# A change to a kernel

A Trainium2 kernel in raw Bass. Each change is traced through the code before it is run; then its result is given, and at the end why.

## The inputs

From the reference program:

~~~python
D_MODEL = 1024
BATCH = 1
SEQ = 512
DEPTH = 1
NSA_HEADS = 16
NSA_KV_GROUPS = 4
NSA_Q_PER_GROUP = NSA_HEADS // NSA_KV_GROUPS
NSA_HEAD_DIM = 64
CMP_BLOCK = 32
CMP_STRIDE = 16
CMP_HIDDEN = 4 * NSA_HEAD_DIM
SEL_BLOCK = 64
SEL_TOPK = 8
WINDOW = 512
Q_BLOCK = 64
SSM_D_INNER = 2 * D_MODEL
SSM_HEAD_DIM = 64
SSM_HEADS = SSM_D_INNER // SSM_HEAD_DIM
SSM_GROUPS = 4
SSM_STATE = 128
SSM_CONV = 4
SSM_CHUNK = 128
FFN_HIDDEN = 2816
FFN_CONV = 3
Q_W = NSA_HEADS * NSA_HEAD_DIM
KV_W = NSA_KV_GROUPS * NSA_HEAD_DIM
NSA_GATE_W = 3 * NSA_HEADS
SSM_BC_W = SSM_GROUPS * SSM_STATE
SSM_XBC_W = SSM_D_INNER + 2 * SSM_BC_W
IN_SIZES = (Q_W, KV_W, KV_W, KV_W, KV_W, KV_W, KV_W, NSA_GATE_W, SSM_D_INNER, SSM_XBC_W, SSM_HEADS, D_MODEL, D_MODEL)
IN_W = Q_W + 6 * KV_W + NSA_GATE_W + SSM_D_INNER + SSM_XBC_W + SSM_HEADS + 2 * D_MODEL
EPS = 1e-6
NEG_INF = -1e30
kernel_name = 'hybrid_nsa_ssd_convglu_block'
~~~

The reference program's inputs, by name, type and shape:

~~~text
x: float32 [1, 512, 1024]
norm1_w: float32 [1, 1024]
w_in: float32 [1, 1024, 9808]
nsa_q_gain: float32 [1, 64]
nsa_k_gain: float32 [1, 3, 64]
cmp_pe_k: float32 [1, 32, 64]
cmp_pe_v: float32 [1, 32, 64]
cmp_wk1: float32 [1, 2048, 256]
cmp_wk2: float32 [1, 256, 64]
cmp_wv1: float32 [1, 2048, 256]
cmp_wv2: float32 [1, 256, 64]
ssm_conv_w: float32 [1, 4, 3072]
ssm_conv_b: float32 [1, 3072]
ssm_dt_bias: float32 [1, 32]
ssm_a_log: float32 [1, 32]
ssm_d: float32 [1, 32]
ssm_norm_w: float32 [1, 2048]
w_proj_a: float32 [1, 1024, 1024]
w_proj_b: float32 [1, 2048, 1024]
w_out: float32 [1, 1024, 1024]
norm2_w: float32 [1, 1024]
ffn_w_up: float32 [1, 1024, 5632]
ffn_conv_w: float32 [1, 3, 5632]
ffn_conv_b: float32 [1, 5632]
ffn_w_down: float32 [1, 2816, 1024]
~~~

## The kernel

This version passes the check below. Parts that the changes do not touch are left out, as marked.

~~~python
from contextlib import ExitStack
import concourse.bass as bass
from concourse import mybir
F32 = mybir.dt.float32
F32R = mybir.dt.float32r
I32 = mybir.dt.int32
ALU = mybir.AluOpType
ACT = mybir.ActivationFunctionType
AX = mybir.AxisListType
ds = bass.ds
P = 128
T = 512
NT = T // P
D = 1024
KD = D // P
G = 4
R = 4
DH = 64
# ... lines 19 to 29 left out
C_Q, C_KC, C_VC, C_KS, C_VS, C_KW, C_VW = 0, 1024, 1280, 1536, 1792, 2048, 2304
# ... lines 31 to 37 left out
GROUP_BLOCKS = 14
GATE_BLOCKS = 2 * KD
EARLY_GATES = 8
U_GRP = B_GRP = PRE_BLOCKS
# ... lines 42 to 47 left out
OB, OC, OQ, OZ, OX = 0, 1, 2, 6, 10
# ... lines 49 to 53 left out
    before = [v for v in range(u) if slot_of(v) == slot_of(u)]
# ... lines 55 to 65 left out
def program(nc, io, out, spill):
    with ExitStack() as ctx:
# ... lines 68 to 123 left out
        cw1 = [sb(f"cw1_{i}", [P, 16, 256], c=pre) for i in range(2)]
        cw2 = [sb(f"cw2_{i}", [P, 2, DH], c=pre) for i in range(2)]
# ... lines 126 to 199 left out
        tb = [bank("t0"), bank("t1")]
# ... lines 201 to 205 left out
        p_loaded, c_loaded, cst_ready, pe_added = (sem(n) for n in ("p_loaded", "c_loaded", "cst_ready", "pe_added"))
# ... lines 207 to 219 left out
        s_fill, s_rel, c_sub, c_exp, pc_ready = (sem(n) for n in (
            "s_fill", "s_rel", "c_sub", "c_exp", "pc_ready"))
# ... lines 222 to 243 left out
        K_BACK, K_CS, K_Y, K_CMP, K_XZ, K_BT, K_ST, K_YO = 0, 4, 5, 17, 43, 47, 49, 52
        K_UNIT = [9, 13, 19, 23, 27, 31, 35, 39]
        def tau_of(g, k):
            if g == 0:
                return TP + k - (4 if k >= K_Y + 4 else 0)
            return TP + g * TG - 4 + (k - K_Y if g == G else k)
# ... lines 250 to 262 left out
        def x_unit(g, q):
            if q >= 4:
                return U_GRP + GROUP_BLOCKS * g + (OB, OC)[q - 4]
            return X0_UNITS[q] if g == 0 else U_GRP + GROUP_BLOCKS * (g - 1) + OX + q
        def wide(t):
            return t[:, :, :].rearrange("p (a b) n -> p a (b n)", a=2)
        def rows_of(slot):
            cw, fw = io["ssm_conv_w"][0], io["ffn_conv_w"][0]
            return [((CW, cw.rearrange("w (b p) -> (w b) p", p=P), 96),
                     (CB_, io["ssm_conv_b"].rearrange("l (b p) -> (l b) p", p=P), 24)),
                    ((FW01, fw[0:2].rearrange("w (b p) -> (w b) p", p=P), 88),
                     (PEK, io["cmp_pe_k"][0].rearrange("(k a) d -> k (a d)", a=2), 16),
                     (PEV, io["cmp_pe_v"][0].rearrange("(k a) d -> k (a d)", a=2), 16)),
                    ((N1, io["norm1_w"].rearrange("l (b p) -> (l b) p", p=P), 8),
                     (N2, io["norm2_w"].rearrange("l (b p) -> (l b) p", p=P), 8),
                     (SN, io["ssm_norm_w"].rearrange("l (b p) -> (l b) p", p=P), 16),
                     (FW2, fw[2:3].rearrange("w (b p) -> (w b) p", p=P), 44),
                     (FBI, io["ffn_conv_b"].rearrange("l (b p) -> (l b) p", p=P), 44))][slot]
# ... lines 281 to 291 left out
        def w_in_cols(c, n=P):
            return io["w_in"][0, :, c:c + n] if isinstance(c, int) else io["w_in"][0, :, ds(c, n)]
        @block.sync
        def _(sp):
            def load(u, parts):
                if u >= 2:
                    sp.wait_ge(w_lo, u - 1)
                for dst, src in parts:
                    sp.dma_start(dst, src).then_inc(w_loaded[u % 2], 16)
            def halves(u, w):
                v, dst = w.rearrange("(k p) n -> p k n", p=P), wraw[u % 2]
                load(u, [(dst[:, 0:4, :], v[:, 0:4, :]), (dst[:, 4:8, :], v[:, 4:8, :])])
# ... lines 304 to 307 left out
            x_v = io["x"][0].rearrange("(i p) d -> p i d", p=P)
            for i in range(NT):
                sp.dma_start(xt[:, i, :], x_v[:, i, :]).then_inc(x_loaded[i], 16)
            sides(0, w_in_cols(C_GATE, 48), 48, w_in_cols(C_DT, 80), 80)
            halves(1, w_in_cols(C_KC))
            sp.wait_ge(prow_zero, 1)
            for slot in range(2):
                for r0, src, n in rows_of(slot):
                    sp.dma_start(prow[r0:r0 + n, slot, :], src).then_inc(p_loaded, 16)
            for half in range(2):
                cols = slice(DH * half, DH * (half + 1))
                sp.dma_start(prow[QG:QG + 1, 0, cols], io["nsa_q_gain"]).then_inc(p_loaded, 16)
                sp.dma_start(prow[KG:KG + 3, 0, cols], io["nsa_k_gain"][0]).then_inc(p_loaded, 16)
            for q, name in enumerate(("ssm_dt_bias", "ssm_a_log")):
                sp.dma_start(drow[:, q, :], io[name].broadcast_to((P, SH))).then_inc(p_loaded, 16)
# ... lines 323 to 334 stand in the diff
                k, v = ((C_KS, C_VS), (C_KW, C_VW))[b - 2]
                sides(u, w_in_cols(g * DH + k, DH), DH, w_in_cols(g * DH + v, DH), DH)
            def x_in(u, g, q):
                halves(u, w_in_cols(g * 512 + (C_X + P * q)))
            def gate_unit(s):
# ... lines 340 to 345 stand in the diff
            for q in range(1, 4):
                x_in(9 + q, 0, q)
            for g in range(G):
                u0 = U_GRP + GROUP_BLOCKS * g
                halves(u0 + OB, w_in_cols(g * P + C_B))
                halves(u0 + OC, w_in_cols(g * P + C_C))
                for b in range(4):
                    if g < G - 1:
                        qkv(u0 + OQ + b, g + 1, b)
                    else:
                        halves(u0 + OQ + b, w_in_cols(b * P + C_GA))
                for b in range(4):
                    halves(u0 + OZ + b, w_in_cols(g * 512 + (C_Z + P * b)))
                for q in range(4):
                    if g < G - 1:
                        x_in(u0 + OX + q, g + 1, q)
                    else:
                        halves(u0 + OX + q, w_in_cols((4 + q) * P + C_GA))
            for s in range(EARLY_GATES, EARLY_GATES + 5):
                gate_unit(s)
            def y_rows(i):
                sp.dma_start(yT[1][:, 4 * i:4 * i + 4, :].bitcast(F32),
                             spill[4 * i:4 * i + 4].rearrange("k p t -> p k t")).then_inc(y_loaded[i], 16)
            sp.wait_ge(bar[0], 3)
            for i in range(2):
                sp.wait_ge(o_stored[i], 16 * (G + 1))
            sp.wait_ge(z_stored, 64 * (G + 1))
# ... lines 373 to 378 left out
            for m in range(KD):
                for q in range(3):
                    if m == 0 and q == 1:
                        y_rows(5)
                    w = (io["w_proj_a"], io["w_proj_b"], io["w_proj_b"])[q][0, D * (q // 2):D * (q // 2 + 1), :]
                    halves(m * 3 + (U_MRG + q), w[:, m * P:(m + 1) * P])
# ... lines 385 to 387 left out
            def out_unit(q):
                wide_load(U_OUT + q, io["w_out"][0], q % 4, q // 4)
# ... lines 390 to 392 left out
            sp.wait_ge(bar[1], 3)
            for i in range(NT):
                sp.dma_start(xres[:, i, :], x_v[:, i, :]).then_inc(xr_loaded, 16)
# ... lines 396 to 399 left out
            for j in range(FB):
                for q in range(2):
                    halves(j * 2 + (U_UP + q), io["ffn_w_up"][0, :, j * P + F * q:j * P + F * q + P])
            out_v = out[0].rearrange("(i p) d -> p i d", p=P)
            def store(n):
                h, i = n // NT, n % NT
                sp.wait_ge(o_ready, n + 1)
                sp.dma_start(out_v[:, i, D // 2 * h:D // 2 * (h + 1)], otile[i][:, :]).then_inc(out_done[i], 16)
            for q in range(FB):
                wide_load(U_DN + q, io["ffn_w_down"][0], q % (FB // 2), q // (FB // 2))
# ... lines 410 to 413 left out
            for i in range(NT):
                sp.wait_ge(out_done[i], 32)
        CONSTS = 7
        @block.gpsimd
        def _(pool):
# ... lines 419 to 447 left out
            pool.wait_ge(c_loaded, 80)
            for g in range(G):
# ... lines 450 to 465 left out
                if g < G - 1:
# ... lines 467 to 470 left out
                    pool.wait_ge(t_fill, tau_of(g, K_YO + 1) + 1)
# ... lines 472 to 474 left out
        def _(pe):
# ... lines 476 to 478 left out
            def transposes(tau, par, pieces):
# ... lines 480 to 484 left out
            def ktile(par, slot, kk, movs, k, last):
                hi, lo = movs[0][:, k, :], movs[1][:, k, :]
                w, wl = whi[slot][:, kk, :], wlo[slot][:, kk, :]
                nc.tensor.matmul(gb[par][:, :], w, hi, start=k == 0, stop=False)
                nc.tensor.matmul(gb[par][:, :], w, lo, start=False, stop=False)
                return nc.tensor.matmul(gb[par][:, :], wl, hi, start=False, stop=last)
            def gemm(B, par, units, movs, between=None, rows_ready=(0, 0)):
# ... lines 492 to 494 left out
                for q, (u, n) in enumerate(units):
# ... lines 496 to 498 left out
                    for kk in range(n):
                        if between and k in between:
                            between[k]()
                        ins = ktile(par, slot_of(u), kk, movs, k, k == total - 1)
                        k += 1
                    ins.then_inc(mm_done, 1)
            def backs(e, g):
                tau = tau_of(g, K_BACK + e)
                par = tau % 2
                pe.wait_ge(tokn_ready, g * 4 + (e + 1))
                transposes(tau, par, [(tb[par][:, P * i:P * (i + 1)], tokn[e][:, i, :]) for i in range(NT)])
            def half_pair(u, h, between=None):
# ... lines 511 to 514 left out
                for t in range(2):
                    cols = slice(P * (2 * h + t), P * (2 * h + t + 1))
                    out_ = gb[u % 2][:, 256 * t:256 * (t + 1)].rearrange("p (a n) -> p a n", a=2)
                    for k in range(KD):
                        if between and (8 * t + k) % 2 == 0 and (8 * t + k) // 2 in between:
                            between[(8 * t + k) // 2]()
# ... lines 521 to 525 left out
            def start():
                def columns(k, tiles):
# ... lines 528 to 531 left out
                    for i in tiles:
                        last = nc.tensor.transpose(xT_banks[k][:, P * i:P * (i + 1)], xt[:, i, P * k:P * (k + 1)],
                                                   ident[:, :])
                    if NT - 1 in tiles:
                        last.then_inc(xT_fill, 1)
                for tiles in ((0, 1), (2, 3)):
                    for i in tiles:
                        pe.wait_ge(xn_ready[i], 1)
                    for k in range(KD - 1):
                        columns(k, tiles)
# ... lines 542 to 553 left out
            def block_of(u, between=None):
                gemm(u, u % 2, [(u, 8)], hT, between)
            pe.wait_ge(const_ready, CONSTS)
            pe.wait_ge(n_loaded, 16 * 5)
            transposes(0, 0, [(tb[0][:, 0:P], prow[:, 2, :])])
            start()
            pe.wait_ge(g_rel, 1)
            transposes(1, 1, [(tb[1][:, P * i:P * (i + 1)], small[:, P * i:P * (i + 1)]) for i in range(NT)])
            for b in range(2, 5):
                block_of(b)
# ... lines 564 to 570 stand in the diff
                    src = (cst, cst2)[k // 8][q]
                    ins = nc.tensor.matmul(tb[0][0:NW, 256 * q:256 * (q + 1)],
                                           src[:, :, :].rearrange("p g n -> p (g n)")[:, k:k + 8 * NW - 7:8],
                                           cw1[q][:, k, :], start=k == 0, stop=k == 15)
            ins.then_inc(t_fill, 1)
            block_of(7)
            def hid_back():
                pe.wait_ge(hid_ready, 1)
                fill(3)
# ... lines 580 to 584 left out
            def second():
                pe.wait_ge(t_rel, 4)
                fill(4)
                for q in range(2):
                    for gg in range(G):
                        for m in range(2):
                            o = (q * G + gg) * DH
                            ins = nc.tensor.matmul(tb[0][0:NC, o:o + DH], hid[:, 2 * q + m, 32 * gg:32 * gg + NC],
                                                   cw2[q][:, m, :], start=m == 0, stop=m == 1)
# ... lines 594 to 598 left out
            for q, w in enumerate((tri_le, gt, ones)):
                ins = nc.tensor.matmul(tb[1][:, P * q:P * (q + 1)].rearrange("p (i h) -> p i h", i=NT), w[:, :],
                                       adt[:, :, :], start=True, stop=True)
            ins.then_inc(t_fill, 1)
            block_of(10)
            block_of(11)
            pe.wait_ge(kc_ready, 1)
            fill(6)
            for gg in range(G):
# ... lines 608 to 614 stand in the diff
                    return tau, tau % 2
                u0 = U_GRP + GROUP_BLOCKS * g
                def comp_scores(tiles):
                    pe.wait_ge(gcopy_ready, g + 1)
                    pe.wait_ge(r_lo, g * 6 + 8)
                    tau, par = T_(K_CS)
                    if tiles[0]:
                        fill(tau)
                    for i in tiles:
                        for r in range(R):
                            o = (i % 2 * R + r) * 64
                            ins = nc.tensor.matmul((tb[par] if i >= 2 else ob)[:, o:o + 64], qs[r][:, P * i:P * (i + 1)],
                                                   kcg[:, :, :].rearrange("p a c -> p (a c)"), start=True, stop=True)
                    if tiles[0]:
# ... lines 629 to 631 left out
                def scores(n):
                    r, br = n // 2, n % 2
                    for q, (bk, tiles) in enumerate(((s0, (3,)), (s1, (2,)), (s2, (1, 0)))):
                        if n:
                            pe.wait_ge(s_rel, g * SG + (3 * (n - 1) + q + 1))
                        for i in tiles:
# ... lines 638 to 643 left out
                def weighted_values(n):
# ... lines 645 to 650 left out
                    for j in range(NT):
                        pe.wait_ge(t_rel, tau_of(g, K_UNIT[n] + j) + 1)
# ... lines 653 to 657 left out
                    if br:
                        pe.wait_ge(vcg_ready, g + 1)
                        pe.wait_ge(t_rel, tau_of(g, K_CMP + 1) + 1)
# ... lines 661 to 663 left out
                    ins.then_inc(pv_done, 1)
                def first_scores():
                    pe.wait_ge(r_lo, g * 6 + 5)
                    pe.wait_ge(pc_copied, 1)
                    scores(0)
                def y_transposes(gy, bs):
                    pe.wait_ge(yn_ready, gy * 4 + 4)
                    for b in bs:
                        tau = tau_of(gy + 1, K_Y + b)
# ... lines 673 to 679 stand in the diff
                    r, br = n // 2, n % 2
                    if 0 < n < 7:
                        scores(n + 1)
                    def comp_transposes():
                        pe.wait_ge(pc_ready, g + 1)
                        for q in range(2):
                            tau, par = T_(K_CMP + q)
                            transposes(tau, par, [(tb[par][:, P * i:P * (i + 1)],
                                                   cs[:, 2 * q + i, :, :].rearrange("p r c -> p (r c)"))
                                                  for i in range(2)])
                    def p_transposes(js):
                        pe.wait_ge(p_ready, g * 8 + (n + 1))
                        for j in js:
                            tau, par = T_(K_UNIT[n] + j)
                            transposes(tau, par, [(tb[par][:, P * (i - j):P * (i - j + 1)],
                                                   prob[n % 2][:, off[i] + P * j:off[i] + P * (j + 1)])
                                                  for i in range(j, NT)])
                    at = {0: (2, 5), 7: (5, 7)}.get(n, (3, 6))
# ... lines 698 to 703 stand in the diff
                    if u in PAIRS or u - 1 in PAIRS:
                        half_pair(u, n % 2, between)
                    else:
                        block_of(u, between)
                def xz_transposes(c):
                    pe.wait_ge(xc_ready, g * 2 + 1)
                    tau, par = T_(K_XZ + c)
                    transposes(tau, par, [(tb[par][:, P * b:P * (b + 1)], xcx[:, b, P * c:P * (c + 1)])
                                          for b in range(4)])
                block_of(u0 + OX, {2: lambda: weighted_values(7), 3: lambda: xz_transposes(0), 4: lambda: xz_transposes(1),
# ... lines 714 to 725 left out
                for q in range(2):
                    tau, par = T_(K_BT + q)
                    transposes(tau, par, [(tb[par][:, P * c:P * (c + 1)], xbc[:, 0, P * (2 * q + c):P * (2 * q + c + 1)])
# ... lines 729 to 733 left out
                def states(c):
                    tau, par = T_(K_ST + c)
                    pe.wait_ge(t_rel, tau_of(g, K_BT + 1) + 1)
                    pe.wait_ge(xdt_ready, g * 4 + (c + 2))
                    fill(tau)
                    nc.tensor.matmul(tb[par][:, :], Bt[:, c, :], xdt2[:, c, :], start=True, stop=True).then_inc(t_fill, 1)
                block_of(u0 + OX + 1, {1: lambda: seg(0), 2: lambda: states(0), 3: lambda: seg(1), 4: lambda: states(1),
                                       6: lambda: states(2)})
                def step(k):
                    c = k // 2
                    yb = (ob, s0)[c % 2]
                    if k == 0:
                        pe.wait_ge(o_fold, g * R + R)
                    if k == 2:
                        pe.wait_ge(s_rel, g * SG + SG)
                    if k >= 4 and k % 2 == 0:
                        pe.wait_ge(yz_ready, g * 4 + (c - 1))
                    pe.wait_ge(m_ready, g * 8 + (k + 1))
                    for h in range(4):
                        e = 4 * (k % 2) + h
                        ins = nc.tensor.matmul(yb[:, DH * e:DH * (e + 1)], Ldec[k % 2][:, h, :],
                                               xdt[:, c, DH * e:DH * (e + 1)], start=e == 0, stop=e == SE - 1)
                    ins.then_inc(ymm, 1)
                    if k < 6:
                        seg(k + 2)
                    if k % 2 == 1 and k < 7:
                        cc = c + 1
                        tau, par = T_(K_YO + c)
                        pe.wait_ge(state_ready, g * 3 + cc)
                        fill(tau)
# ... lines 764 to 775 stand in the diff
            pe.drain().then_inc(bar[0], 1)
            ya = [y[:, 0:8, :] for y in yT]
            yb_ = [y[:, 8:24, :] for y in yT]
            for b in range(2, GATE_BLOCKS - EARLY_GATES):
                block_of(U_GAT + b)
            for m2 in range(KD // 2):
                for j in range(2):
                    def U(q):
                        return m2 * 6 + (U_MRG + 3 * j + q), 8
# ... lines 785 to 850 left out
        def _(act):
# ... lines 852 to 887 left out
            nc.scalar.activation(spt[5][:, 0, :], drow[:, 1, :], ACT.Exp).then_inc(ea_log, 1)
# ... lines 889 to 904 left out
            def evac_x(g, q):
                u = x_unit(g, q)
                act.wait_ge(mm_done, u + 1)
                if g:
                    act.wait_ge(conv_done, 6 * g)
                nc.scalar.activation(raw_tile(q), gb[u % 2][:, :], ACT.Copy).then_inc(g_rel, 1)
                hi(u + 3)
# ... lines 912 to 938 left out
            nc.scalar.activation(spt[1][:, :, :], spt[1][:, :, :], ACT.Exp).then_inc(sp_exp, 1)
# ... lines 940 to 948 left out
            evac_x(0, 0)
# ... lines 950 to 957 left out
            nc.scalar.activation(dec[:, :, :, :].rearrange("p q i h -> p (q i h)"), tb[1][:, 0:384], ACT.Exp).then_inc(t_rel, 1)
            evac_x(0, 1)
            evac_x(0, 2)
# ... lines 961 to 984 left out
            def y_back_out(g):
                act.wait_ge(t_rel, tau_of(g + 1, K_Y))
                for b in range(4):
                    tau = tau_of(g + 1, K_Y + b)
# ... lines 989 to 999 left out
            for g in range(G):
                u0 = U_GRP + GROUP_BLOCKS * g
                def T_(k):
                    tau = tau_of(g, k)
                    return tau, tau % 2
# ... lines 1005 to 1008 left out
                def evac_z(n):
                    u, h, half = u0 + OQ + n, n % 2, n // 2 - 2
# ... lines 1011 to 1014 left out
                def evac_mid(n):
                    if n == 0:
                        act.wait_ge(v_lo, g * 2 + 2)
                    if n >= 4:
                        evac_z(n)
                    elif g < G - 1:
                        evac_tokens(u0 + OQ + n, n % 2, n >= 2)
                    else:
                        evac_gate(u0 + OQ + n, gate_tile(n))
                def evac_late(q):
                    if g < G - 1:
                        evac_x(g + 1, q)
# ... lines 1027 to 1035 stand in the diff
                                             scale=pcol[:, 0, gain:gain + 1]).then_inc(r_hi, 1)
                    else:
                        r = 0 if e == 0 else 2
# ... lines 1039 to 1046 stand in the diff
                if g == 0:
                    head_bias(0, 0)
                heads_high(2)
                heads_high(3)
                evac_x(g, 4)
                if g == 0:
                    value_high(0)
                    value_high(1)
                    comp_bias(0)
# ... lines 1056 to 1065 left out
                def exps(n, tiles=(3, 2, 1, 0)):
                    for i in tiles:
                        act.wait_ge(s_rel, g * SG + (3 * n + {3: 0, 2: 1, 1: 2, 0: 2}[i] + 1))
                        o, w = off[i], P * (i + 1)
                        nc.scalar.activation(prob[n % 2][:, o:o + w], sneg[n % 2][:, o:o + w], ACT.Exp, scale=-1.0,
# ... lines 1071 to 1074 left out
                        act.wait_ge(adt_split, 1)
                    if k >= 2:
                        act.wait_ge(seg_fill, g * 8 + (k - 1))
                    for h in range(4):
                        e = g * SE + 4 * (k % 2) + h
                        ins_ = nc.scalar.activation(amask_lo[k % 2][:, h, :], tri_le[:, :], ACT.Copy,
                                                    scale=adtr[:, 1, k // 2, e:e + 1].bitcast(F32))
                    ins_.then_inc(am_lo, 1)
                exps(0)
# ... lines 1084 to 1093 stand in the diff
                        nc.scalar.activation(xcx[:, :, :], xcx[:, :, :], ACT.Silu).then_inc(xc_ready, 1)
                    if n in (2, 4, 6):
                        out_half(n // 2 - 1)
                    if n == 5:
                        o_out(0)
                    if n % 2 == 0 and 0 < n < 6:
                        head_bias(g, n // 2 + 1)
                    for j in range(NT):
                        tau, par = T_(K_UNIT[n] + j)
                        w = P * (NT - j)
                        t_wait(tau)
                        if n > 0 and j == 0:
                            act.wait_ge(pv_done, g * 8 + n)
# ... lines 1107 to 1112 stand in the diff
                            t_wait(tau)
                            nc.scalar.activation(pcT[0][:, 256 * q:256 * (q + 1)], tb[par][:, 0:256], ACT.Copy).then_inc(pcT_hi, 1)
                    if n == 0:
                        exps(1)
                    elif n < 7:
                        exps(n + 1, (1, 0))
                    if n < 6:
                        first_tap(g, CONVS[n])
                    evac_mid(n)
                    if n == 2 and g < G - 1:
                        comp_bias(g + 1)
                act.wait_ge(g_rel, u0 + OX)
# ... lines 1125 to 1129 left out
                for c in range(NT):
                    tau, par = T_(K_XZ + c)
                    t_wait(tau)
                    if c == 2:
                        t_wait(tau_of(g, K_XZ + 3))
                    nc.scalar.activation(xd[c], tb[par][:, :], ACT.Copy).then_inc(t_rel, 1)
# ... lines 1136 to 1138 left out
                act.wait_ge(t_rel, tau_of(g, K_BT))
                for q in range(2):
                    tau, par = T_(K_BT + q)
                    t_wait(tau)
                    nc.scalar.activation(Bt[:, 2 * q:2 * q + 2, :].rearrange("p c n -> p (c n)"), tb[par][:, 0:256],
                                         ACT.Copy).then_inc(t_rel, 1)
                def seg_e(k):
# ... lines 1146 to 1148 left out
                    nc.scalar.activation(Ldec[k % 2][:, :, :].rearrange("p h n -> p (h n)"), (s1, s2)[k % 2][:, :],
                                         ACT.Exp).then_inc(seg_exp, 1)
# ... lines 1151 to 1153 left out
                for c in range(3):
                    if c == 1:
                        seg_e(1)
                    tau, par = T_(K_ST + c)
                    t_wait(tau)
                    dst = state[:, 0, :] if c == 0 else stc[:, c - 1, :]
                    nc.scalar.activation(dst, tb[par][:, :], ACT.Copy).then_inc(t_rel, 1)
                am_low(2)
                am_low(3)
                evac_late(1)
                for k in range(8):
                    if k < 6:
                        seg_e(k + 2)
                    if k < 4:
                        am_low(k + 4)
# ... lines 1169 to 1174 stand in the diff
                        evac_late(2)
            y_square(G - 1, 3)
            evac_late(3)
            y_scale(G - 1)
            act.wait_ge(z_stored, 64 * G)
            y_back_out(G - 1)
            for b in range(2):
                evac_gate(U_GAT + b, gate_tile(EARLY_GATES + b))
            act.drain().then_inc(bar[0], 1)
# ... lines 1184 to 1216 left out
            def x1_square(n):
                h, i = n // NT, n % NT
                act.wait_ge(x1_ready, n + 1)
                if n >= 2:
                    act.wait_ge(x1_sumsq, n - 1)
                nc.scalar.activation(u_c[n % 2][:, :], x1[:, i, D // 2 * h:D // 2 * (h + 1)], ACT.Square,
                                     accum_out=xss[:, h, i:i + 1]).then_inc(x1_sumsq, 1)
# ... lines 1224 to 1227 left out
            for q in range(KD):
                if q < KD - 1:
                    hi(U_OUT + q + 3)
                if q == 5:
                    x1_square(0)
                    x1_square(1)
                    h2_high(0)
                    h2_high(1)
                if q == 6:
                    x1_square(2)
# ... lines 1238 to 1248 stand in the diff
            def silu_gate(j):
                act.wait_ge(u_conv, j * 2 + 2)
                nc.scalar.activation(u_c[0][:, :], u_c[0][:, :], ACT.Silu).then_inc(silu_u, 1)
            def a_round(j):
                act.wait_ge(a_ready, j + 1)
                dst = aT[0][:, j, :] if isinstance(j, int) else aT[0][:, ds(j, 1), :].rearrange("p a t -> p (a t)")
                nc.scalar.activation(dst, u_a[:, :], ACT.Copy).then_inc(a_hi, 1)
            for j in range(1, FB):
                hi(j * 2 + (U_UP + 2))
# ... lines 1258 to 1265 left out
        def _(dve):
# ... lines 1267 to 1290 left out
            def lo(u):
                dve.wait_ge(w_hi, u + 1)
                V.tensor_tensor(wlo[slot_of(u)][:, :, :], wraw[u % 2][:, :, :], whi[slot_of(u)][:, :, :].bitcast(F32),
                                ALU.subtract).then_inc(w_lo, 1)
# ... lines 1295 to 1419 left out
            dve.wait_ge(c_loaded, 80)
# ... lines 1421 to 1438 left out
            def value_low(g, br):
                dve.wait_ge(v_hi, g * 2 + (br + 1))
                V.tensor_tensor(vst[:, br, :, 1, :], tokq[:, 2 + br, :, DH:P], vst[:, br, :, 0, :].bitcast(F32),
                                ALU.subtract).then_inc(v_lo, 1)
            for g in range(G):
                u0 = U_GRP + GROUP_BLOCKS * g
                def T_(k):
                    return tau_of(g, k)
                def rel(k):
# ... lines 1448 to 1456 stand in the diff
                                               t_[rows, :].bitcast(F32), ALU.mult, ALU.subtract).then_inc(r_lo, 1)
                    dve.wait_ge(r_lo, g * 6 + (4 if e == 0 else 8))
                    dve.sem_inc(t_rel, 1)
                def k_lo(e):
                    dve.wait_ge(r_hi, g * 6 + (e + 2))
                    gain = HEADS[e][1]
                    V.scalar_tensor_tensor(kll[e - 1][:, :], tb[T_(K_BACK + e) % 2][:, :], pcol[:, 0, gain:gain + 1],
# ... lines 1464 to 1470 stand in the diff
                q_lo(3, 2)
                def ttr(n):
                    r = n // 2
                    dve.wait_ge(hb_ready, g * R + r + 1)
                    for q, (bk, tiles) in enumerate(((s0, (3,)), (s1, (2,)), (s2, (1, 0)))):
                        dve.wait_ge(s_fill, g * SG + (3 * n + q + 1))
                        for i in tiles:
                            o, w = 256 if i == 0 else 0, P * (i + 1)
# ... lines 1479 to 1487 left out
                lo(u0 + 2)
# ... lines 1489 to 1491 left out
                for half in range(2):
                    if half:
                        dve.wait_ge(t_fill, T_(K_CS) + 1)
                    part = (ob, tb[T_(K_CS) % 2])[half][:, :].rearrange("p (n a c) -> p n a c", a=2, c=32)
                    rows = slice(8 * half, 8 * half + 8)
                    seq.done(V.tensor_tensor(cs3[:, rows, :], part[:, :, 0, 0:NC], cb3[:, rows, :], ALU.add))
                    seq.fence()
                    V.tensor_tensor(cs3[:, rows, :], part[:, :, 1, 0:NC], cs3[:, rows, :],
# ... lines 1500 to 1502 left out
                seq.done(V.tensor_reduce(cstat[:, 0, :], cs3, AX.X, ALU.max))
                seq.fence()
                V.tensor_tensor(cs3, cs3, cstat[:, 0, :].unsqueeze(2).broadcast_to((P, NT * R, NC)),
                                ALU.subtract).then_inc(c_sub, 1)
                lo(u0 + 3)
                def comp_probs():
                    dve.wait_ge(c_exp, g + 1)
                    seq.done(V.tensor_reduce(cstat[:, 0, :], cs3, AX.X, ALU.add))
# ... lines 1511 to 1520 left out
                    V.tensor_tensor(cs3, cs3, cstat[:, 0, :].unsqueeze(2).broadcast_to((P, NT * R, NC)),
                                    ALU.mult).then_inc(pc_ready, 1)
                def scale(n):
                    r, br = n // 2, n % 2
                    dve.wait_ge(p_exp, g * 32 + (4 * n + 4))
                    seq.done(V.reciprocal(pscale[n % 2][:, :], rsum[n % 2][:, :]))
                    seq.fence()
                    seq.done(V.tensor_tensor(pscale[n % 2][:, :], pscale[n % 2][:, :], gcols[:, :, r, 1 + br], ALU.mult))
                    seq.fence()
                    for i in range(NT):
                        pr = prob[n % 2][:, off[i]:off[i] + P * (i + 1)]
                        ins_ = V.tensor_scalar(pr, pr, pscale[n % 2][:, i:i + 1], None, ALU.mult)
# ... lines 1533 to 1542 stand in the diff
                                        pT[0][:, offT[j]:offT[j] + w].bitcast(F32), ALU.subtract).then_inc(t_rel, 1)
                def cmp_low():
                    for q in range(2):
                        dve.wait_ge(pcT_hi, g * 2 + (q + 1))
                        cols = slice(256 * q, 256 * (q + 1))
                        V.tensor_tensor(pcT[1][:, cols], tb[T_(K_CMP + q) % 2][:, 0:256], pcT[0][:, cols].bitcast(F32),
                                        ALU.subtract).then_inc(t_rel, 1)
                def out_fold(r):
                    dve.wait_ge(o_half, g * R + (r + 1))
                    half = slice(DH * (r % 2), DH * (r % 2) + DH)
                    V.tensor_tensor(obuf[r // 2][half, :], ob[half, :], obuf[r // 2][half, :], ALU.add).then_inc(o_fold, 1)
                def bc(ap, n=SE, w=DH):
                    return ap.unsqueeze(2).broadcast_to((P, n, w))
                def heads(ap):
                    return ap.rearrange("p (e d) -> p e d", e=SE)
                for n in range(8):
                    scale(n)
                    if n < 7:
# ... lines 1561 to 1566 stand in the diff
                    if n == 3 and g < G - 1:
                        dve.wait_ge(g_rel, u0 + OQ + 2)
                        q_sums()
# ... lines 1570 to 1576 stand in the diff
                    if n == 1:
                        cmp_low()
                    if 0 < n < 7:
                        conv(g, CONVS[n - 1])
                if g < G - 1:
                    seq.fence()
                    qk_root(g + 1)
                out_fold(3)
                for c in range(NT):
# ... lines 1586 to 1597 left out
                lo(u0 + 12)
                def combine(c):
                    dve.wait_ge(ymm, g * 8 + (2 * c + 2))
                    yb = (ob, s0)[c % 2]
                    if c == 0:
                        dve.wait_ge(z_ready, g + 1)
                        dve.wait_ge(xd_ready, g * 4 + 1)
                    seq.done(V.tensor_tensor(xd[c], yb[:, :], xd[c], ALU.add))
                    seq.fence()
                    V.tensor_tensor(zs[:, c, :], xd[c], zs[:, c, :], ALU.mult).then_inc(yz_ready, 1)
                def from_state(c):
                    dve.wait_ge(t_fill, T_(K_YO + c - 1) + 1)
                    if c > 1:
                        dve.wait_ge(yz_ready, g * 4 + c)
                    V.tensor_tensor(heads(yoff[:, :]), heads(tb[T_(K_YO + c - 1) % 2][:, :]),
                                    bc(dec[:, 0, c, ds(g * SE, SE)]), ALU.mult).then_inc(t_rel, 1)
                    rel(K_YO + c - 1)
# ... lines 1615 to 1625 stand in the diff
                            V.tensor_copy(rstd[:, 0:1], state[:, 0, 0:1]).then_inc(state_ready, 1)
                        else:
                            seq.done(V.tensor_tensor(heads(state[:, k, :]), heads(state[:, k - 1, :]),
                                                     bc(dec[:, 2, k, ds(g * SE, SE)]), ALU.mult))
                            seq.fence()
                            V.tensor_tensor(state[:, k, :], state[:, k, :], stc[:, k - 1, :], ALU.add).then_inc(state_ready, 1)
                            dve.wait_ge(state_ready, g * 3 + (k + 1))
                    if k == 3:
                        lo(u0 + 13)
# ... lines 1635 to 1642 stand in the diff
            lo(U_GAT + 2)
            lo(U_GAT + 3)
            dve.drain().then_inc(bar[0], 1)
            dve.wait_ge(bar[0], 3)
            dve.sem_inc(mrg_ready, 2)
            for s in range(EARLY_GATES + 2, GATE_BLOCKS):
                lo(U_GAT - EARLY_GATES + s + 2)
                if s > EARLY_GATES + 2:
                    i = s - EARLY_GATES - 3
# ... lines 1652 to 1764 left out
_INS = ['x', 'norm1_w', 'w_in', 'nsa_q_gain', 'nsa_k_gain', 'cmp_pe_k', 'cmp_pe_v', 'cmp_wk1', 'cmp_wk2', 'cmp_wv1',
        'cmp_wv2', 'ssm_conv_w', 'ssm_conv_b', 'ssm_dt_bias', 'ssm_a_log', 'ssm_d', 'ssm_norm_w', 'w_proj_a',
        'w_proj_b', 'w_out', 'norm2_w', 'ffn_w_up', 'ffn_conv_w', 'ffn_conv_b', 'ffn_w_down']
def kernel(**inputs):
# ... lines 1769 to 1772 left out
    arrays, io = {}, {}
    for name in _INS:
        a = np.ascontiguousarray(inputs[name])
        arrays[f"in_{name}"] = a
        io[name] = nc.dram_tensor(f"in_{name}", a.shape, mybir.dt.from_np(a.dtype), kind="ExternalInput").ap()
    out = nc.dram_tensor("out", (1, T, D), F32, kind="ExternalOutput").ap()
    spill = nc.dram_tensor("spill", (24, P, T), F32, kind="Internal").ap()
    program(nc, io, out, spill)
    r = run_bass_kernel_spmd(nc, [arrays], core_ids=[0])
    return r.results[0]["out"]
~~~

## The check

Each version is built for the chip and then run in the instruction-level simulator with its race detector on. The run must end, and the outputs must be finite and agree with the reference within bounds. A version can fail by a data race, a semaphore race, a deadlock, NaN or inf, wrong values, a read of memory that it has not written, or a refusal by the build. The simulator fills memory that was never written with NaN and refuses most reads of bytes that still belong to an earlier tile.

## Change 1, to the kernel above

~~~diff
--- before.py
+++ after.py
@@ -323,12 +323,11 @@
             sp.dma_start(drow[:, 2, :], io["ssm_d"].broadcast_to((P, SH))).then_inc(c_loaded, 16)
             halves(2, w_in_cols(C_KC + P))
             halves(3, w_in_cols(C_KC + 2 * P))
-            for q, name in enumerate(("cmp_wk1", "cmp_wv1")):
-                sp.dma_start(cw1[q][:, :, :], io[name][0].rearrange("(k p) n -> p k n", p=P)).then_inc(c_loaded, 16)
-            for q, name in enumerate(("cmp_wk2", "cmp_wv2")):
-                sp.dma_start(cw2[q][:, :, :], io[name][0].rearrange("(k p) n -> p k n", p=P)).then_inc(c_loaded, 16)
-            for b in range(4, 5):
-                halves(b, w_in_cols(C_KC + P * (b - 1)))
+            def compressor(tiles, names):
+                for tile, name in zip(tiles, names):
+                    sp.dma_start(tile[:, :, :], io[name][0].rearrange("(k p) n -> p k n", p=P)).then_inc(c_loaded, 16)
+            compressor(cw1[0:1], ("cmp_wk1",))
+            halves(4, w_in_cols(C_KC + 3 * P))
             def qkv(u, g, b):
                 if b < 2:
                     return halves(u, w_in_cols(g * 256 + (C_Q + P * b)))
@@ -340,6 +339,8 @@
                 halves(s + (U_GAT - EARLY_GATES), w_in_cols(s * P + C_GA))
             qkv(5, 0, 0)
             qkv(6, 0, 1)
+            compressor(cw1[1:2], ("cmp_wv1",))
+            compressor(cw2, ("cmp_wk2", "cmp_wv2"))
             x_in(7, 0, 0)
             qkv(8, 0, 2)
             qkv(9, 0, 3)
@@ -564,7 +565,7 @@
             half_pair(5, 0)
             half_pair(6, 1)
             pe.wait_ge(pe_added, 4)
-            pe.wait_ge(c_loaded, 64)
+            pe.wait_ge(c_loaded, 80)
             fill(2)
             for q in range(2):
                 for k in range(16):
@@ -608,7 +609,7 @@
                 ins = nc.tensor.transpose(tb[0][:, 32 * gg:32 * gg + NC],
                                           kdup[:, gg, :, :].rearrange("p a d -> p (a d)"), ident[0:NC, 0:NC])
             ins.then_inc(t_fill, 1)
-            block_of(12, {6: lambda: backs(0, 0), 7: lambda: backs(1, 0)})
+            block_of(12, {2: lambda: backs(0, 0), 5: lambda: backs(1, 0)})
             for g in range(G):
                 def T_(k):
                     tau = tau_of(g, k)
@@ -673,7 +674,7 @@
                         transposes(tau, tau % 2, [(tb[tau % 2][:, P * c:P * (c + 1)], zs[:, c, P * b:P * (b + 1)])
                                                   for c in range(NT)])
                 block_of(u0 + OB, {1: lambda: backs(2, g), 3: lambda: backs(3, g), 6: first_scores})
-                late_y = {6: lambda: y_transposes(g - 1, (0, 1)), 7: lambda: y_transposes(g - 1, (2, 3))} if g else {}
+                late_y = {6: lambda: y_transposes(g - 1, (0, 1)), 7: lambda: y_transposes(g - 1, (2,))} if g else {}
                 block_of(u0 + OC, {1: lambda: comp_scores((0, 1)), 3: lambda: comp_scores((2, 3)), 5: lambda: scores(1),
                                    **late_y})
                 for n in range(8):
@@ -698,6 +699,8 @@
                     between = {at[0]: lambda: p_transposes((0, 1)), at[1]: lambda: p_transposes((2, 3))}
                     if n:
                         between[1] = lambda: weighted_values(n - 1)
+                    elif g:
+                        between[0] = lambda: y_transposes(g - 1, (3,))
                     if n == 1:
                         between[7] = comp_transposes
                     u = u0 + OQ + n
@@ -764,12 +767,9 @@
                         nc.tensor.matmul(tb[par][:, :], xbc[:, 1, P * cc:P * (cc + 1)], state[:, cc - 1, :],
                                          start=True, stop=True).then_inc(t_fill, 1)
                 block_of(u0 + OX + 2, {0: lambda: step(0), 2: lambda: step(1), 4: lambda: step(2), 6: lambda: step(3)})
-                def last_step():
-                    step(7)
-                    if g < G - 1:
-                        backs(0, g + 1)
-                ahead = {7: lambda: backs(1, g + 1)} if g < G - 1 else {}
-                block_of(u0 + OX + 3, {0: lambda: step(4), 2: lambda: step(5), 4: lambda: step(6), 6: last_step, **ahead})
+                ahead = {3: lambda: backs(0, g + 1), 7: lambda: backs(1, g + 1)} if g < G - 1 else {}
+                block_of(u0 + OX + 3, {0: lambda: step(4), 2: lambda: step(5), 4: lambda: step(6), 6: lambda: step(7),
+                                       **ahead})
             block_of(U_GAT, {7: lambda: y_transposes(G - 1, (0,))})
             block_of(U_GAT + 1, {0: lambda: y_transposes(G - 1, (1,)), 1: lambda: y_transposes(G - 1, (2,)),
                                  2: lambda: y_transposes(G - 1, (3,))})
@@ -1027,9 +1027,10 @@
                     else:
                         act.wait_ge(conv_done, G * 6)
                         evac_gate(u0 + OX + q, gate_tile(4 + q))
-                def heads_high(e):
+                def heads_high(e, g=g):
                     gain = HEADS[e][1]
-                    tau, par = T_(K_BACK + e)
+                    tau = tau_of(g, K_BACK + e)
+                    par = tau % 2
                     t_wait(tau)
                     if e in (1, 2):
                         nc.scalar.activation(khh[e - 1][:, :], tb[par][:, :], ACT.Copy,
@@ -1039,8 +1040,9 @@
                         for rows in (slice(0, DH), slice(DH, P)):
                             nc.scalar.activation(qs[r + rows.start // DH][rows, :], tb[par][rows, :], ACT.Copy,
                                                  scale=pcol[rows, 0, gain:gain + 1]).then_inc(r_hi, 1)
-                heads_high(0)
-                if g:
+                if g == 0:
+                    heads_high(0)
+                else:
                     y_square(g - 1, 3)
                 heads_high(1)
                 evac_x(g, 3)
@@ -1084,10 +1086,7 @@
                 if g:
                     y_scale(g - 1)
                     y_back_out(g - 1)
-                evac_x(g, 5)
-                act.wait_ge(c_sub, g + 1)
                 cs3 = cs[:, :, :, :].rearrange("p i r c -> p (i r) c")[:, :, 0:NC]
-                nc.scalar.activation(cs3, cs3, ACT.Exp).then_inc(c_exp, 1)
                 for n in range(8):
                     if n == 7:
                         act.wait_ge(conv_done, g * 6 + 6)
@@ -1107,6 +1106,10 @@
                         nc.scalar.activation(pT[0][:, offT[j]:offT[j] + w], tb[par][:, 0:w], ACT.Copy).then_inc(pT_hi, 1)
                         if 0 < n < 7 and j == 1:
                             exps(n + 1, (3, 2))
+                        if n == 0 and j == 1:
+                            evac_x(g, 5)
+                            act.wait_ge(c_sub, g + 1)
+                            nc.scalar.activation(cs3, cs3, ACT.Exp).then_inc(c_exp, 1)
                     if n == 1:
                         for q in range(2):
                             tau, par = T_(K_CMP + q)
@@ -1169,6 +1172,8 @@
                     if k < 2 and g < G - 1:
                         head_bias(g + 1, k)
                         value_high(k)
+                    if k == 7 and g < G - 1:
+                        heads_high(0, g + 1)
                     if k >= 3 and k % 2 == 1:
                         y_square(g, (k - 3) // 2)
                     if k == 5:
@@ -1238,11 +1243,11 @@
                     x1_square(3)
                     h2_high(2)
                     h2_high(3)
+            for n in range(NT, 2 * NT):
+                x1_square(n)
             for k in range(4, KD):
                 h2_high(k)
             hi(U_UP + 2)
-            for n in range(NT, 2 * NT):
-                x1_square(n)
             hi(U_UP + 3)
             act.wait_ge(rrow_fill, 1)
             nc.scalar.activation(rrow[:, :], tb[0][:, :], ACT.Copy).then_inc(rrow_ready, 1)
@@ -1448,9 +1453,9 @@
                     dve.wait_ge(t_rel, T_(k) + 1)
                 gcols = gates[:, :, ds(g * 12, 12)].rearrange("p i (r b) -> p i r b", b=3)
                 cs3 = cs[:, :, :, :].rearrange("p i r c -> p (i r) c")[:, :, 0:NC]
-                def q_lo(e, r):
+                def q_lo(e, r, g=g):
                     dve.wait_ge(r_hi, g * 6 + (2 if e == 0 else 6))
-                    bank_ = tb[T_(K_BACK + e) % 2]
+                    bank_ = tb[tau_of(g, K_BACK + e) % 2]
                     for rows, other in ((slice(0, DH), slice(DH, P)), (slice(DH, P), slice(0, DH))):
                         t_ = qs[r + rows.start // DH]
                         V.scalar_tensor_tensor(t_[other, :], bank_[rows, :], pcol[rows, 0, QG:QG + 1],
@@ -1464,7 +1469,8 @@
                                            khh[e - 1][:, :].bitcast(F32), ALU.mult, ALU.subtract).then_inc(r_lo, 1)
                     dve.wait_ge(r_lo, g * 6 + (e + 4))
                     dve.sem_inc(t_rel, 1)
-                q_lo(0, 0)
+                if g == 0:
+                    q_lo(0, 0)
                 k_lo(1)
                 lo(u0 + 1)
                 k_lo(2)
@@ -1533,10 +1539,10 @@
                         if i < NT - 1:
                             seq.done(ins_)
                     ins_.then_inc(p_ready, 1)
-                def p_low(n):
+                def p_low(n, js=range(NT)):
                     if n == 0 and g:
                         rel(K_UNIT[0] - 1)
-                    for j in range(NT):
+                    for j in js:
                         dve.wait_ge(pT_hi, g * 32 + (4 * n + j + 1))
                         w = P * (NT - j)
                         V.tensor_tensor(pT[1][:, offT[j]:offT[j] + w], tb[T_(K_UNIT[n] + j) % 2][:, 0:w],
@@ -1561,6 +1567,8 @@
                         ttr(n + 1)
                     if n in (2, 4, 6):
                         out_fold(n // 2 - 1)
+                    if n == 0:
+                        p_low(0, (0, 1))
                     lo(u0 + 4 + n)
                     if n == 2 and g < G - 1:
                         key_consts(g + 1)
@@ -1570,7 +1578,7 @@
                     if n == 5 and g < G - 1:
                         dve.wait_ge(g_rel, u0 + OQ + 4)
                         k_sums()
-                    p_low(n)
+                    p_low(n, range(NT) if n else (2, 3))
                     if n == 0:
                         comp_probs()
                         value_consts(g)
@@ -1615,11 +1623,13 @@
                     dve.wait_ge(xd_ready, g * 4 + (c + 1))
                     seq.done(V.tensor_tensor(xd[c], xd[c], yoff[:, :], ALU.add))
                     seq.fence()
-                for k in range(8):
+                def masked(k):
                     c = k // 2
                     dve.wait_ge(seg_exp, g * 8 + (k + 1))
                     V.tensor_tensor(Ldec[k % 2][:, :, :], Ldec[k % 2][:, :, :],
                                     CBm[:, c:c + 1, :].broadcast_to((P, 4, P)), ALU.mult).then_inc(m_ready, 1)
+                for k in range(6):
+                    masked(k)
                     if k < 3:
                         rel(K_ST + k)
                         if k == 0:
@@ -1635,8 +1645,13 @@
                     if k >= 3 and k % 2 == 1:
                         combine((k - 3) // 2)
                         from_state((k - 1) // 2)
-                    if k == 5:
-                        lo(u0 + 14)
+                masked(6)
+                masked(7)
+                combine(2)
+                from_state(3)
+                if g < G - 1:
+                    q_lo(0, 0, g + 1)
+                lo(u0 + 14)
                 combine(3)
             y_root(G - 1)
             lo(U_GAT + 1)
~~~

### Trace

1. The hunks in order.
 - SP: the `cw1`/`cw2` loads are split. `cmp_wk1` stays early; `cmp_wv1` and both `cw2` loads go behind units 5 and 6 (`c_loaded`).
 - PE: the compressor wait goes from `c_loaded` 64 to 80.
 - PE: `backs(0,0)` and `backs(1,0)` move from points 6 and 7 to 2 and 5 of block 12.
 - PE: `y_transposes(g-1,(3,))` leaves block OC for point 0 of block OQ (`tb`, `t_fill`).
 - PE: `backs(0,g+1)` moves from after step(7) to point 3 of block OX+3.
 - ACT: `heads_high` takes a group, and for g>0 head 0 runs at k==7 of the group before (`qs`, `r_hi`).
 - ACT: `evac_x(g,5)` and the `cs3` Exp move behind j==1 of unit 0 (`raw_tile`, `g_rel`, `c_exp`).
 - ACT: `x1_square(4..7)` moves ahead of `h2_high(4..7)`.
 - DVE: `q_lo` takes a group, and head 0 runs ahead for g>0 (`r_lo`, `t_rel`).
 - DVE: `p_low(0)` is split around `lo(u0+4)`.
 - DVE: the `masked` loop is cut at 6, with the tail written out and `lo(u0+14)` later.

2. Loads. Increments of `c_loaded` are ssm_d 16, wk1 16, wv1 16 and cw2 2×16, which make 80. The PE wait is now the full count. The Trainium skill's DMA page says only the full increments prove that the data landed, so 80 is stronger than 64. Each slice zips correctly: `cw1[0:1]` with one name, `cw1[1:2]` with one, `cw2` with two.
 Can the later loads starve PE? Unit 6 waits for `w_lo` ≥ 5, that is lo(0) to lo(4). PE runs `half_pair(5, 0)` and `half_pair(6, 1)` before the compressor, and these already need units 5 and 6. So nothing behind `fill(2)` could have been needed for lo(4). The visible `dve.wait_ge(c_loaded, 80)` is placed just before the group loop; the earlier DVE lines are left out. No cycle appears in printed lines.

3. Block 12. Both `backs` still lie inside the same gemm, whose only signal is `mm_done` at the end. Moving from 6/7 to 2/5 crosses no signal and keeps the tau order. Closed.

4. The y transpose of b=3. Its tau offset is K_Y+3 = 8, and the next fill is K_UNIT[0] = 9, at point 2 of block OQ. Point 0 precedes point 2, so fills stay in order 5, 6, 7, 8, 9. In `half_pair` the index is `(8 * t + k) // 2`, and 0 is reached once, at t=0, k=0. For g=3 `block_of` is used and key 0 is honoured too. n=0 takes `elif g`, so key 0 clashes with neither at=(2,5) nor key 1.
 Could ACT's `y_back_out(g-1)`, which needs b=3, block something that block OQ needs before point 0? Its weights are hi(u0+2) and hi(u0+3). hi(u0+3) comes from `evac_x(g,4)`, before `exps(0)`; lo(u0+3) precedes DVE's n loop. Its gb bank, of parity u0, is released by that same `evac_x(g,4)`. So PE reaches point 0 without `evac_x(g,5)`. Closed.

5. ACT unit 0. The new order is pT copies j=0,1, then `evac_x(g,5)` with hi(u0+4), then the `c_sub` wait, the Exp, then j=2,3. DVE at n=0 runs scale(0), ttr(1), p_low j=0,1, lo(u0+4), p_low j=2,3.
 Would lo(u0+4) before p_low(0,(0,1)) have locked? That is the reason for the split. As written, ACT j=0 and 1 need PE fills at offsets 9 and 10. The fill at 9 reuses the bank of 7 and the one at 10 that of 8, both released by ACT. p_low j=0,1 release 9 and 10, and PE may then fill 11 and 12 at point 5. hi(u0+4) needs load u0+4, which needs `w_lo` ≥ u0+3, that is lo(u0+2), done before the loop. `c_sub` is incremented before the loop. `evac_x(g,5)` needs `mm_done` of OC, earlier on PE. No cycle.
 `rel(K_UNIT[0] - 1)` runs twice for n=0; the second wait is for a value already reached. js covers (0,1) and then (2,3), so `t_rel` receives four increments as before.
 `comp_probs` waits for `c_exp` after p_low j=2,3, by when ACT has issued the Exp without depending on DVE after j=1. PE's next block, OQ+1, needs `g_rel` of OC, given in mid-loop. Closed.

6. backs(0,g+1) at point 3 of OX+3. step(5) at point 2 fills K_YO+2 (offset 54). The next group's offset 0 follows it in tau. Its bank is that of K_YO+1, released by `from_state(2)`, which DVE runs at k=5. That needs combine(1), with `ymm` at 8g+4, so step(3), in the preceding block. masked(5) needs seg(5), issued by step(3), and ACT's seg_e(5) at k=3. None depends on step(6).
 `tokn_ready` is Pool's. Its printed wait is `t_fill` of K_YO+1, which step(3) supplies; the rest of that Pool code is left out.

7. ACT and DVE for head 0 ahead. ACT at k=7 waits for the fill of step 6's backs, then makes two `r_hi` increments. The count before is 6(g+1), so it reaches 6(g+1)+2. `q_lo(0,0,g+1)` waits for exactly that. Its printed waits use `g` for `r_hi` and `r_lo`, and the parameter g shadows the loop's, so the last wait is `r_lo` ≥ 6(g+1)+4. In the same scale k_lo waits for e+4, that is 5 for e=1, so two earlier increments plus 2 from q_lo give 4. Consistent.
 The bank is `tau_of(g, ...) % 2` in both engines with the new g; a stale `T_` would have picked the wrong parity, and both were replaced.
 The last old readers of `qs[0]` and `qs[1]` are score matmuls of group g, issued on PE before backs(0,g+1). The Trainium skill's PSUM page says matmuls complete in program order, and ACT waits for the later `t_fill`, so the overwrite is ordered.
 DVE reads the bank only after both ACT reads (`r_hi`), so no two engines are in it together. `t_rel` comes from from_state(3) and then q_lo, both on DVE, so backs(1,g+1) cannot take its bank early.

8. Cycle test at the tail. masked(6) and masked(7) need seg_e(6) and seg_e(7), at ACT k=4 and 5, before heads_high at k=7. PE's step(6) and step(7) then run, and combine(2) needs `ymm` 8g+6 from step(5). ACT's y_square(g,2) follows heads_high and needs combine(2)'s work, which does not wait for it. DVE's q_lo waits only for heads_high. lo(u0+14) needs hi(u0+14), from `evac_late(1)` ahead of ACT's k loop. hi(u0+15) in evac_late(2) needs load u0+15, hence lo(u0+13), at k=3, not the delayed lo. hi(u0+16) comes with `evac_x(g,3)` in the next group, after lo(u0+14). PE's first block of that group needs lo(u0+14), which DVE reaches before combine(3). Closed.

9. The `masked` rewrite. The old k=6 did masked only, and k=7 did masked, combine(2), from_state(3); k<3 and k==3 never apply there. The new tail is the same order. At the next group `if g == 0` skips both heads_high(0) and q_lo(0,0), so neither head is done twice. For g=3 both lookaheads are gated by g < G-1. Counts remain 6 per group.

10. x1_square. n=4..7 read x1's second half, whose columns feed h2 k=4..7. A transposed k needs all four token tiles of that half, so `x1_ready` 5..8 should not depend on h2_high(4). `u_c` is alternated, with the `x1_sumsq` wait kept. The DVE lines there are left out, so this stays a small risk.

11. Weighing. No new operand type, buffer or bank appears; the counts close. The riskiest new access is the early overwrite of `qs` and the `tb` bank by head 0 of the next group, closed for ACT's write of `qs` by its `t_fill` wait, for DVE's by `r_hi` ≥ 6(g+1)+2, and for the bank by the release in from_state(2). What remains lies in unprinted Pool and DVE lines. The forecast is that the version passes.

Verdict before the run: it passes the check (chance of passing: 85 in 100).

### Result

The version passed the check. It also gave the right result on a Trainium2 chip.

## Why change 1 passed

A near version failed with a semaphore race:

~~~text
SemaphoreRace: PE (I-1068) waits for semaphore $114 c_loaded >= 64, which can be met by SP (I-89) (incremented it to 48), SP (I-90) (incremented it to 64) and also by SP (I-90) (incremented it to 64), SP (I-91) (incremented it to 80): on hardware the wait may pass after either.
~~~

From that version to this one:

~~~diff
--- before.py
+++ after.py
@@ -566,5 +566,5 @@
             half_pair(6, 1)
             pe.wait_ge(pe_added, 4)
-            pe.wait_ge(c_loaded, 64)
+            pe.wait_ge(c_loaded, 80)
             fill(2)
             for q in range(2):
~~~

The easiest place to break is the compressor's wait on PE, now `pe.wait_ge(c_loaded, 80)`. Five DMAs raise `c_loaded` by 16 each: `ssm_d` to 16, `cmp_wk1` 32, `cmp_wv1` 48, `cmp_wk2` 64, `cmp_wv2` 80. The last three now follow `qkv(5, 0, 0)` and `qkv(6, 0, 1)`. Only the total of 80 needs every increment, so no other set can meet it; it covers both `cw1` tiles and both `cw2` tiles.

The near version differs only in keeping 64. Its message says the wait can be met by I-89 (to 48) and I-90 (to 64), or also by I-90 and I-91 (to 80). By the counts these are likely `cmp_wv1`, `cmp_wk2` and `cmp_wv2`. The rule behind the message is that, where a wait has to be met by DMA increments that may still be in flight, one which it does not count must be ordered after the wait or after the increments that it counts. The DMA page agrees: completion is not FIFO per issuing engine, and a shared semaphore's intermediate value does not tell which bytes landed.

The kernel before also waited for 64 and passed. There all five loads preceded units 5 and 6 on SP, and PE ran `half_pair(5, 0)` and `half_pair(6, 1)` before its wait. So units 5 and 6, which PE had already used, were loaded behind all five, and likely none of the five increments was still in flight at the wait; the printed lines do not show how. The new version's chip run gave the right result.

The trace in hindsight. Step 2 decided it: it added the increments to 80 and called 80 the full count. It did not say that 64 would race in the new load order; the near run shows that.

Step 5 is false in "both released by ACT" and in the banks named, for g=0. There `tau_of` gives K_UNIT[0] the value TP+5 and the next fill TP+6. Their banks were last used at TP+3, `backs(3, 0)`, released by DVE in `q_lo(3, 2)`, and at TP+4, K_CS, not by offsets 7 and 8. Its `rel(K_UNIT[0] - 1)` runs only for g>0. Its hint that the split of `p_low(0)` avoids a lock is not borne out either: ACT's copies j=0 and 1 need only the fills at `K_UNIT[0]` and the next offset, which do not wait for `p_low(0, (0, 1))`, so the printed lines show no lock with `lo(u0 + 4)` first. The finding of no cycle stands.

Steps 6, 7 and 10 rested partly on left-out lines: Pool's `tokn_ready`, the earlier `r_lo` increments and `x1_ready`. The pass settles these for the checker.

To carry over. When DMAs sharing one semaphore are moved behind other loads, recount each wait on it: a wait below the total of the increments that may be in flight can be met by the wrong transfers, unless each increment it does not count is ordered after the wait or after the counted ones, even if the same number passed in the old order.
